# A change to a kernel

A Trainium2 kernel in raw Bass. Each change is traced through the code before it is run; then its result is given, and at the end why.

## The inputs

From the reference program:

~~~python
D_MODEL = 1024
BATCH = 1
SEQ = 256
DEPTH = 1
A_HEADS = 8
A_HEAD_DIM = 64
A_WIDTH = A_HEADS * A_HEAD_DIM
MOBA_BLOCK = 256
MOBA_TOPK = 3
MOBA_Q_CHUNK = 32
B_HEADS = 8
B_NOPE = 64
B_ROPE = 32
B_V = 64
B_WIDTH = B_HEADS * B_V
Q_LORA = 256
KV_LORA = 128
MLA_Q_BLOCK = 128
PEER_HEADS = 8
PEER_NKEYS = 128
PEER_EXPERTS = PEER_NKEYS * PEER_NKEYS
PEER_HALF = 128
PEER_QDIM = 2 * PEER_HALF
PEER_TOPK = 16
PEER_TOKEN_CHUNK = 128
ROPE_THETA = 10000.0
RMS_EPS = 1e-6
IN_WIDTHS = (A_WIDTH, A_WIDTH, A_WIDTH, Q_LORA, KV_LORA, B_ROPE, D_MODEL, D_MODEL)
IN_TOTAL = 3 * A_WIDTH + Q_LORA + KV_LORA + B_ROPE + 2 * D_MODEL
DEPTH_2 = 2
PLE_DIM = 256
N_EVEN = (DEPTH_2 + 1) // 2
N_ODD = DEPTH_2 // 2
A_WIDTH_2 = D_MODEL // 2
A_GROUPS = 4
A_GROUP_DIM = A_WIDTH_2 // A_GROUPS
A_CHUNK = 128
B_HEADS_2 = 4
B_HEAD_DIM = (D_MODEL // 2) // B_HEADS_2
B_WIDTH_2 = B_HEADS_2 * B_HEAD_DIM
B_CONV = 4
B_CHUNK = 64
C_HEADS = 8
C_HEAD_DIM = D_MODEL // (2 * C_HEADS)
Q_BLOCK = 128
def setup_inputs(seed=0):
    out = dict(first_inputs(seed))
    for name, value in second_inputs(seed + 1).items():
        if name != "x":
            out[name + "_2"] = value
    return out
def setup_inputs(seed=0):
    import zlib
    import numpy as np
    out = dict(_drawn_inputs(seed))
    spreads = {}
    factors = {'mix_norm_g': 7.725,
     'q_norm_g': 8.0,
     'kv_norm_g': 8.0,
     'ffn_norm_g': 26.08,
     'gmlp_v_gain_2': 3.643,
     'gdn_a_log_2': 3.092,
     'attn_q_gain_2': 2.991,
     'attn_k_gain_2': 3.301,
     'diff_lambda_2': 5.582,
     'ln_ple_2': 5.002}
    for name, (base, spread) in spreads.items():
        noise = np.random.default_rng([zlib.crc32(name.encode()), seed]).standard_normal(out[name].shape)
        drawn = base * np.exp(spread * noise) if base else spread * noise
        out[name] = __import__('jax').numpy.asarray(drawn.astype(out[name].dtype))
    for name, factor in factors.items():
        out[name] = (out[name] * factor).astype(out[name].dtype)
    return out
~~~

## The kernel

This version passes the check below. Parts that the changes do not touch are left out, as marked.

~~~python
from contextlib import ExitStack
import math
import numpy as np
import concourse.bass as bass
from concourse import mybir
F32 = mybir.dt.float32
F32R = mybir.dt.float32r
BF16 = mybir.dt.bfloat16
FP16 = mybir.dt.float16
U32 = mybir.dt.uint32
I32 = mybir.dt.int32
ACT = mybir.ActivationFunctionType
ALU = mybir.AluOpType
AX_X = mybir.AxisListType.X
P = 128
SEQ, D = 256, 1024
NT = SEQ // P
KD = D // P
# ... lines 19 to 26 left out
PE_H, NKEYS, TOPK = 8, 128, 16
# ... lines 28 to 31 left out
GATE = 2.0 ** 15
# ... lines 33 to 36 left out
RING = 4
AHEAD = 3
# ... lines 39 to 43 left out
R_START, R_QUERY, R_LAST, R_EVEN, R_MLP, R_PLE, R_ODD = 0, 1, 2, 3, (4, 7), (5, 8), 6
# ... lines 45 to 55 left out
R_LAM = R_SG + 128
R_ALOG = R_LAM + 256
# ... lines 58 to 64 stand in the diff
    def rows(name, src, blocks, c0, width):
        first[name] = len(plan)
        plan.extend((src, "row", k, c0, width) for k in blocks)
    def cols(name, src, blocks):
        first[name] = len(plan)
# ... lines 70 to 88 left out
    for layer in range(2):
# ... lines 90 to 98 left out
        for f in range(D_FF // P + 1):
            if f < D_FF // P:
                plan.append((f"w_mlp1_{layer}", "col", f, 0, D))
            if f:
                plan.append((f"w_mlp2_{layer}", "row", f - 1, 0, D))
        rows(f"gate{layer}", f"w_gate_{layer}", range(KD), 0, D)
# ... lines 105 to 120 stand in the diff
LOOPS.update({FIRST[f"mlp{n}"] + MLP_SKIP: MLP_ROUNDS for n in range(2)})
SOLVE = [
# ... lines 123 to 174 left out
def program(nc, ins, out):
    ctx = ExitStack()
    with ctx:
        base = -(-nc.sbuf_base // 32) * 32
        def at(name, offset, shape, dtype=F32):
            return nc.alloc_sbuf_tensor_at(name, shape, dtype, offset=base + offset)
        sems = {}
        def sem(name):
            name = SHARED.get(name, (name, 0))[0]
            if name not in sems:
                sems[name] = ctx.enter_context(nc.semaphore(name))
            return sems[name]
        def upto(name, value):
            return value + SHARED.get(name, (name, 0))[1]
        KB = 1024
        BIG, HT, MISC = 48 * KB, 176 * KB, 192 * KB
        w_raw = at("w_raw", 0, [P, RING, 1024])
        w_hi = at("w_hi", 16 * KB, [P, RING, 1024], F32R)
        w_lo = at("w_lo", 32 * KB, [P, RING, 1024], F32R)
        hT = at("hT", HT, [P, 2, KD, SEQ], F32R)
        hT_hi, hT_lo = hT[:, 0], hT[:, 1]
        misc_at = [MISC]
        def small(name, shape, dtype=F32):
            size = (2 if dtype in (BF16, FP16) else 4) * int(np.prod(shape[1:]))
            t = at(name, misc_at[0], shape, dtype)
            misc_at[0] += -(-size // 32) * 32
            return t
        ident = small("ident", [P, P])
# ... lines 203 to 208 left out
        HOT2 = misc_at[0]
# ... lines 210 to 212 left out
        gH = small("gH", [P, SEQ, 2], FP16)
        HOT1 = misc_at[0]
# ... lines 215 to 222 stand in the diff
        masks = at("masks", GT_AT, [P, 6, P])
        ones = at("ones", HOT2 + 3 * KB + KB // 2, [P, P])
# ... lines 225 to 227 left out
        rstd = small("rstd", [P, 2])
# ... lines 229 to 240 left out
        gc = small("gc", [P, 8])
        egc = small("egc", [P, 8])
# ... lines 243 to 248 stand in the diff
        def big(name, kb, shape, dtype=F32):
            assert kb * KB + 4 * int(np.prod(shape[1:])) <= 128 * KB, name
            return at(name, BIG + int(kb * KB), shape, dtype)
        X = big("X", 120, [P, NT, D])
# ... lines 253 to 277 left out
        sums = big("sums", 119.625, [P, 16, 2])
# ... lines 279 to 285 stand in the diff
        tk_s2 = big("tk_s2", 104, [P, 256])
        tk_v = big("tk_v", 105, [P, NT, 16, TOPK])
        tk_i = big("tk_i", 107, [P, NT, 16, TOPK], U32)
        tk_if = big("tk_if", 109, [P, NT, 16, TOPK])
        tk_bv = big("tk_bv", 111, [P, NT, PE_H, TOPK])
        tk_bp = big("tk_bp", 112, [P, NT, PE_H, TOPK], U32)
        tk_pa = big("tk_pa", 113, [P, 2, NT, PE_H, TOPK], U32)
        tk_pf = big("tk_pf", 115, [P, 2, NT, PE_H, TOPK])
# ... lines 294 to 302 stand in the diff
        RD = big("RD", 93, [P, NT, P])
# ... lines 304 to 359 left out
        p_lo = big("p_lo", 45, [P, 2, SEQ], F32R)
# ... lines 361 to 367 stand in the diff
        norm_banks = [col[0], col[1], mb[0], mb[1]]
# ... lines 369 to 382 left out
        def have_rstd(eng, which, t=NT - 1):
            eng.wait_ge(sem("rstd"), NT * which + t + 1)
# ... lines 385 to 388 left out
        key_bits = acc[0][:, P + SEQ:P + SEQ + NKEYS // 2]
# ... lines 390 to 396 stand in the diff
        rope_ps = [col[1], mb[0]]
        head_r = col[0][:, 0:32]
# ... lines 399 to 425 left out
        def acc_full(eng, g, bank):
            if bank < 3:
                eng.wait_ge(sem("acc_full"), 3 * GROUPS.index(g) + bank + 1)
            else:
                used(eng, last_of[g])
        def used(eng, j, i=0):
            eng.wait_ge(sem(f"used{j % RING}"), upto(f"used{j % RING}", j // RING + i + 1))
        @block.sync
        def _(sp):
            sp.dma_start(X[:, 0, :], x_dram[:, 0, :]).then_inc(sem("x0_in"), 16)
            sp.dma_start(cols[:, :], ins["cols"]).then_inc(sem("cols_in"), 16)
            def load(j, src=None, i=0):
                s = j % RING
                use = j // RING + i
                if j >= RING:
                    sp.wait_ge(sem(f"hi{s}"), upto(f"hi{s}", use))
                    sp.wait_ge(sem(f"lo{s}"), upto(f"lo{s}", use))
# ... lines 443 to 446 left out
                sp.dma_start(dst, src_of(j) if src is None else src).then_inc(sem(f"raw{s}"), 16)
            j = 0
            while j < len(PLAN):
                if j == RING:
                    sp.dma_start(pos_i[:, :], ins["positions"]).then_inc(sem("pos_in"), 16)
                    sp.dma_start(rows_f[:, :], ins["freqs"].to_broadcast([P, N_FREQ])).then_inc(
                        sem("freq_in"), 16)
# ... lines 454 to 466 stand in the diff
                    sp.dma_start(rows[:, :], ins["rows"].to_broadcast([P, R_ALL])).then_inc(
# ... lines 468 to 479 left out
            for b in range(4):
                t, c = b // 2, slice((b % 2) * 512, (b % 2 + 1) * 512)
# ... lines 482 to 488 stand in the diff
            def hi_in(j, i=0):
                pe.wait_ge(sem(f"hi{j % RING}"), upto(f"hi{j % RING}", j // RING + i + 1))
            def lo_in(j, i=0):
                pe.wait_ge(sem(f"lo{j % RING}"), upto(f"lo{j % RING}", j // RING + i + 1))
# ... lines 493 to 495 left out
            def row_chunk(j, i, hi, lo, first, last, freed=None, second_half=None, order=range(NT),
                          bank_free=None, by_half=False, freed_at=lambda t, n: 2 * t + n + 1):
                s = j % RING
                chunk_in(j, i)
                turns = [(t, n) for t in order for n in range(2)]
                if by_half:
                    turns = [(t, n) for n in range(2) for t in order]
                for i, (t, n) in enumerate(turns):
                    if t and n == 0 and second_half:
                        second_half()
                    if bank_free:
                        bank_free(t, n)
                    a, b = splits_of(j)[n]
                    o = acc[2 * t + n][:, 0:b - a]
                    if first and freed:
                        pe.wait_ge(sem(freed), upto(freed, freed_at(t, n)))
                    mm(o, hi(t), w_hi[:, s, a:b], start=first, stop=False)
                    mm(o, hi(t), w_lo[:, s, a:b], start=False, stop=False)
                    m = mm(o, lo(t), w_hi[:, s, a:b], start=False, stop=last)
                    if last and i < 3:
                        m.then_inc(sem("acc_full"), 1)
                m.then_inc(sem(f"used{s}"), 1)
            def row_group(g, freed, hi=None, lo=None, blocks=None, norm=None, before=None,
                          stream=None, last_by_half=False, **chunk):
                j0 = FIRST[g]
                hi = hi or (lambda k: lambda t: hT_hi[:, k, t * P:(t + 1) * P])
                lo = lo or (lambda k: lambda t: hT_lo[:, k, t * P:(t + 1) * P])
# ... lines 523 to 533 left out
            def col_chunk(j, i, bank, norm=None, hi=hT_hi, lo=hT_lo):
                s = j % RING
                chunk_in(j, i)
                wh = w_hi[:, s, :].rearrange("p (k n) -> p k n", k=KD)
                wl = w_lo[:, s, :].rearrange("p (k n) -> p k n", k=KD)
# ... lines 539 to 560 left out
                pe.wait_ge(sem("hT"), KD * norm + k + 1)
# ... lines 562 to 569 left out
            pe.wait_ge(sem("ident"), 2)
# ... lines 571 to 726 left out
            for n in range(16):
# ... lines 728 to 736 left out
                col_chunk(FIRST["query"] + n, 0, n % 2, norm=T_QUERY if n == 0 else None,
                          hi=hq_hi, lo=hq_lo)
                if n in (5, 8, 12):
                    key_scores((5, 8, 12).index(n))
            def u_chunk(q, r):
                n = r * 4 + q
                if not (isinstance(n, int) and n < 2):
                    pe.wait_ge(sem("u_sum"), n - 1)
                slot = (U0 + q) % RING
# ... lines 746 to 758 stand in the diff
                pe.wait_ge(sem("hot"), s + 1)
                if s >= 2:
                    pe.wait_ge(sem("gated"), s - 1)
                for t in range(QUAD):
                    o = mb[s % 2][:, t * P:(t + 1) * P]
# ... lines 764 to 780 stand in the diff
                    pe.wait_ge(sem("qp"), 15)
# ... lines 782 to 797 left out
            for s in range(0, STEPS, 2):
# ... lines 799 to 801 left out
                u_chunk((s + 1) % 4, (HALF + s + 1) // 4)
            v_round(0, first=True)
# ... lines 804 to 809 stand in the diff
            pe.wait_ge(sem("r_diag"), 1)
# ... lines 811 to 849 left out
            def uv_half(k, t):
                j, rows_ = FIRST["uv"] + k, slice(t * P, (t + 1) * P)
# ... lines 852 to 1170 left out
        def _(act):
            f = nc.scalar.activation
            counts = {}
            def then(ins, name):
                counts[name] = counts.get(name, 0) + 1
                ins.then_inc(sem(name), 1)
                act.wait_ge(sem(name), upto(name, counts[name]))
# ... lines 1178 to 1201 left out
                      ACT.Copy, scale=gain_of(turn, k)).then_inc(sem("hT_hi"), 1)
# ... lines 1203 to 1272 left out
            for u in range(A_H + B_H):
# ... lines 1274 to 1278 left out
                f(Pr[:, u % 2, P:3 * P], Sm[:, u % 2, P:3 * P], ACT.Exp, bias=mx[:, u, 1:2],
                  scale=-1.0, accum_out=sums[:, u, 1:2]).then_inc(sem("exp"), 1)
# ... lines 1281 to 1312 left out
            def key_scores(b):
                for t in range(NT):
                    act.wait_ge(sem("scT"), 2 * b + t + 1)
                    f(SC[:, t, 4 * b:4 * b + 4, :].rearrange("p a n -> p (a n)"), mb[t][:, :],
                      ACT.Copy, scale=rstd[:, t:t + 1]).then_inc(sem("sc"), 1)
            for n in range(16):
                if n == 3:
                    for k in range(KD):
                        if k % 2 == 0:
                            act.wait_ge(sem("fullT"), k + 2)
                        f(hT_hi[:, k, :], block_of(T_EXPERTS, k), ACT.Copy).then_inc(
                            sem("hT_hi"), 1)
# ... lines 1325 to 1328 left out
                f(QPT[:, n, :], col[n % 2][:, 0:SEQ], ACT.Copy).then_inc(sem("qp"), 1)
            def u_chunk(q, r):
# ... lines 1331 to 1336 stand in the diff
                tok = slice(QUAD * s, QUAD * s + QUAD)
                gate = mb[s % 2][:, :].rearrange("p (t c) -> p c t", t=QUAD)
                f(act_e[:, known:NKEYS, tok], gate[:, known:NKEYS, :], ACT.Copy).then_inc(
                    sem("gate_kept"), 1)
            def gelu_gated(s):
                n, known = HALF + s, QUAD * (s + 1)
                act.wait_ge(sem("u_sum"), n + 1)
# ... lines 1344 to 1351 stand in the diff
                if q == 1:
# ... lines 1353 to 1357 left out
            for n in range(LOOPED - 4, HALF):
                if n == FILLED_AT - 4:
# ... lines 1360 to 1367 stand in the diff
                split(U0 + HALF + s + AHEAD)
# ... lines 1369 to 1375 stand in the diff
            split(U0 + HALF + STEPS - 1 + AHEAD)
            gelu_gated(STEPS - 1)
            def gated_hi(r, q):
                c = 4 * r + q % 4 if q < 4 else 4 * (r + 1) + q % 4
# ... lines 1380 to 1386 stand in the diff
                    if q < count:
# ... lines 1388 to 1396 stand in the diff
            row_squares("ev_v", (1,))
            split_to(FIRST["zba"] + 7)
# ... lines 1399 to 1407 left out
            for t in range(NT):
                acc_full(act, "zba", 2 * t + 1)
                f(stat[:, 8 * t:8 * t + 8], acc[2 * t + 1][:, 0:8], ACT.Copy,
                  scale=r12[:, t:t + 1]).then_inc(sem("ba"), 1)
            act.wait_ge(sem("sp"), upto("sp", 1))
# ... lines 1413 to 1417 left out
            for t in range(NT):
                acc_full(act, "zba", 2 * t)
                f(Z[:, t, :], acc[2 * t][:, :], ACT.Silu, scale=r12[:, t:t + 1]).then_inc(
# ... lines 1421 to 1425 left out
            act.wait_ge(sem("sp"), upto("sp", 2))
# ... lines 1427 to 1448 left out
            def times_egc(dst, src, ready, name):
                act.wait_ge(sem(ready), upto(ready, 1))
                for t in range(NT):
                    for h in range(G_H):
                        x = f(dst[:, t, h, :], src[:, t, h, :], ACT.Copy,
                              scale=egc[:, 4 * t + h:4 * t + h + 1])
# ... lines 1455 to 1628 left out
        def _(pool):
            g = nc.gpsimd
            counts = {}
            def then(ins, name):
                counts[name] = counts.get(name, 0) + 1
                ins.then_inc(sem(name), 1)
                pool.wait_ge(sem(name), upto(name, counts[name]))
# ... lines 1636 to 1648 left out
            def rest(j, i=0):
                s = j % RING
                pool.wait_ge(sem(f"hi{s}"), upto(f"hi{s}", j // RING + 1 + i))
                if j >= RING:
                    used(pool, j - RING, i)
                w = PLAN[j][4]
                g.tensor_tensor(w_lo[:, s, 0:w], w_raw[:, s, 0:w], w_hi[:, s, 0:w].bitcast(F32),
                                ALU.subtract).then_inc(sem(f"lo{s}"), 1)
            def block_masks():
                pool.wait_ge(sem("gate"), STEPS)
                used(pool, V0 + 1)
                causal_mask(causal1, NEG)
                for c, base in ((0, 0), (1, P), (2, 0)):
                    g.iota(dist[:, c * P:(c + 1) * P], [[-1, P]], base=base, channel_multiplier=1,
                           allow_small_or_imprecise_dtypes=True).then_inc(sem("iota"), 1)
                then(g.memset(ones[:, :], 1.0), "ones")
                def within(m, size):
                    v = masks[:, m, :].rearrange("p (b f) -> p b f", f=size)
                    then(g.memset(masks[:, m, :], 1.0), "masks")
                    then(g.affine_select(out=v, in_=v, compare_op=ALU.is_ge, fill=0.0, base=0,
                                         pattern=[[-size, P // size], [0, size]],
                                         channel_multiplier=1), "masks")
                    then(g.affine_select(out=v, in_=v, compare_op=ALU.is_ge, fill=0.0,
                                         base=size - 1, pattern=[[size, P // size], [0, size]],
                                         channel_multiplier=-1), "masks")
                def triangle(m, base, step, mult):
                    v = masks[:, m, :]
                    then(g.affine_select(out=v, in_=v, compare_op=ALU.is_ge, fill=0.0, base=base,
                                         pattern=[[step, P]], channel_multiplier=mult), "masks")
                for m, size in ((0, 16), (1, 64), (2, 64), (3, 16), (5, 32)):
                    within(m, size)
                triangle(0, -1, -1, 1)
                triangle(1, -1, 1, -1)
                triangle(2, 0, 1, -1)
                then(g.tensor_tensor(masks[:, 4, :], masks[:, 5, :], masks[:, 3, :], ALU.subtract),
# ... lines 1684 to 1689 stand in the diff
                    sem("wst"), 1)
            then(g.memset(minus_half[:, :], -0.5), "half")
            norms = [0]
            def row_rstd():
                for t in range(NT):
# ... lines 1695 to 1698 left out
                    g.tensor_tensor(rstd[:, r], ms[:, r], minus_half[:, r], ALU.pow).then_inc(
                        sem("rstd"), 1)
# ... lines 1701 to 1757 left out
            def delta_and_gmlp_maps():
# ... lines 1759 to 1769 left out
                for t in range(NT):
                    for m in range(M_G):
                        i = 4 * t + m
                        x = UV[:, t, 512 + m * P:512 + (m + 1) * P]
                        last = g.tensor_scalar(x, x, gsum[:, i:i + 1], gvar[:, i:i + 1], ALU.add,
# ... lines 1775 to 1778 left out
                                ALU.mult).then_inc(sem("gv"), 1)
                pool.wait_ge(sem("dec"), 4)
# ... lines 1781 to 1786 stand in the diff
                if j in norm_at:
                    row_rstd()
                if j == FIRST["zba"] + 3:
                    have_rstd(pool, R_LAST)
                    g.tensor_scalar(r12, rstd[:, :], 1.0, None, ALU.mult).then_inc(sem("r1_kept"), 1)
                if j == FIRST["zba"] + 5:
# ... lines 1793 to 1795 left out
                    g.tensor_tensor(r12, r12, rstd[:, :], ALU.mult).then_inc(sem("r12"), 1)
                for layer in range(2):
                    if j == FIRST[f"gate{layer}"]:
                        row_rstd()
                        have_rstd(pool, R_MLP[layer])
# ... lines 1801 to 1807 stand in the diff
                    with pool.Fori(0, LOOPS[j]) as i:
# ... lines 1809 to 1842 left out
        def _(dve):
            v = nc.vector
            counts = {}
            def then(ins, name="dve"):
                counts[name] = counts.get(name, 0) + 1
                ins.then_inc(sem(name), 1)
                dve.wait_ge(sem(name), upto(name, counts[name]))
# ... lines 1850 to 1852 left out
            def over(ap, shape, axis):
                return ap.unsqueeze(axis).to_broadcast(shape)
# ... lines 1855 to 1864 left out
                        dve.wait_ge(sem("hT_hi"), KD * turn + k + 2)
# ... lines 1866 to 1869 left out
                        op0=ALU.mult, op1=ALU.subtract).then_inc(sem("hT"), 1)
# ... lines 1871 to 1896 left out
            def residual(g, old=X, unscale=1.0):
                for t, n, a in banks(g):
                    c = slice(n * 512, (n + 1) * 512)
                    if g.startswith("mlp"):
                        x = v.scalar_tensor_tensor(out=X[:, t, c], in0=a[:, :], scalar=rsq[:, t:t + 1],
                                                   in1=old[:, t, c], op0=ALU.mult, op1=ALU.add)
                    elif unscale != 1.0:
                        x = v.scalar_tensor_tensor(out=X[:, t, c], in0=a[:, :], scalar=unscale,
                                                   in1=old[:, t, c], op0=ALU.mult, op1=ALU.add)
                    else:
                        x = v.tensor_tensor(X[:, t, c], a[:, :], old[:, t, c], ALU.add)
                    x.then_inc(sem("ev_" + g), 1)
# ... lines 1909 to 2035 left out
            gated = {}
# ... lines 2037 to 2075 left out
            for k in range(KD):
                if k % 2 == 0:
                    dve.wait_ge(sem("hT_hi"), KD * T_EXPERTS + k + 2)
                v.tensor_tensor(hT_lo[:, k, :], block_of(T_EXPERTS, k),
                                hT_hi[:, k, :].bitcast(F32), ALU.subtract).then_inc(sem("hT"), 1)
            summed = [0]
            def both_halves():
                n = summed[0]
# ... lines 2084 to 2090 stand in the diff
            def room(columns):
                cost = columns + 230
# ... lines 2093 to 2108 left out
            dve.wait_ge(sem("ev_wout"), upto("ev_wout", 4))
            dve.wait_ge(sem("iota"), 1)
            dve.wait_ge(sem("hT"), KD * (T_EXPERTS + 1))
# ... lines 2112 to 2122 left out
            first = first_ps.rearrange("p (t h a) -> p t h a", t=NT, h=PE_H)
# ... lines 2124 to 2177 left out
            then(v.reciprocal(stat[:, 16:32], stat[:, 16:32]))
            dve.wait_ge(sem("dve"), picked)
# ... lines 2180 to 2185 stand in the diff
            then(v.tensor_scalar(gH[:, :, :], twice(mb[0][:, 0:SEQ]), GATE, None, ALU.mult))
            then(v.scalar_tensor_tensor(out=gL[:, :, :], in0=twice(mb[0][:, 0:SEQ]), scalar=GATE,
# ... lines 2188 to 2216 left out
            def apply_gates(s):
                dve.wait_ge(sem("gate"), s + 1)
                known = HALF + s
# ... lines 2220 to 2222 left out
                dve.wait_ge(sem("gelu"), known)
                e = act_e[:, 0:known, tok]
                v.tensor_tensor(e, gate[:, 0:known, :], e, ALU.mult).then_inc(sem("gated"), 1)
            def merge(s):
                dve.wait_ge(sem("gelu"), HALF + s + 1)
                dve.wait_ge(sem("gate_kept"), s + 1)
                dve.wait_ge(sem("gated"), s + 1)
# ... lines 2230 to 2238 stand in the diff
            gate_hots(0)
            both_halves()
            first_hot(1)
            second_hot(1)
# ... lines 2243 to 2249 stand in the diff
                if s + 2 < STEPS:
# ... lines 2251 to 2253 left out
                if s:
# ... lines 2255 to 2262 stand in the diff
                s = j % RING
                dve.wait_ge(sem(f"hi{s}"), upto(f"hi{s}", j // RING + 1 + i))
# ... lines 2265 to 2280 stand in the diff
            for t in range(NT):
                have_rstd(dve, R_LAST, t)
# ... lines 2283 to 2297 left out
            then(v.tensor_tensor(sp_e, sp_e, sp_x, ALU.min), "sp")
            def softplus():
                dve.wait_ge(sem("sp_exp"), upto("sp_exp", 1))
                then(v.tensor_scalar(sp_u, sp_e, 1.0, None, ALU.add), "sp")
# ... lines 2302 to 2532 left out
            dve.wait_ge(sem("hT"), KD * (T_ODD + 1))
# ... lines 2534 to 2640 left out
def kernel(**inputs):
# ... lines 2642 to 2658 left out
    arrays = {
# ... lines 2660 to 2673 left out
        "w_out": a["w_out"][0],
        "w_query": col_form(a["w_peer_query"][0]),
# ... lines 2676 to 2681 stand in the diff
        "w_out_e": a["w_out_e_2"][0],
        "w_qkv_o": a["w_qkv_o_2"][0],
# ... lines 2684 to 2694 left out
    ins = {k: nc.dram_tensor(f"in_{k}", x.shape, mybir.dt.from_np(x.dtype),
# ... lines 2696 to 2700 left out
~~~

## The check

Each version is built for the chip and then run in the instruction-level simulator with its race detector on. The run must end, and the outputs must be finite and agree with the reference within bounds. A version can fail by a data race, a semaphore race, a deadlock, NaN or inf, wrong values, a read of memory that it has not written, or a refusal by the build. The simulator fills memory that was never written with NaN and refuses most reads of bytes that still belong to an earlier tile.

## Change 1, to the kernel above

~~~diff
--- before.py
+++ after.py
@@ -58,7 +58,12 @@
 R_DT = R_ALOG + 4
 R_ALL = R_DT + 4
 N_FREQ = A_DH // 2 + B_ROPE // 2
-ROWS_OVER = -(-R_ALL // SEQ)
+SPARSE = 32
+DENSE = SEQ - SPARSE
+PARTS = P // SPARSE
+SLOTS = PE_H * TOPK // PARTS
+PACK = 2 * SLOTS + 1
+ROWS_OVER = -(-R_ALL // DENSE)
 OUT_ORDER = [(n, b) for b in range(4) for n in range(2)]
 def chunk_plan():
     plan, first = [], {}
@@ -105,16 +110,22 @@
         rows(f"ple{layer}", f"w_ple_{layer}", range(PLE // P), 0, D)
     return plan, first
 PLAN, FIRST = chunk_plan()
-GROUPS = ["qk", "vc", "ga", "qup", "kvup", "br_a", "br_b", "wout", "v", "zba", "uv", "out_e",
+GROUPS = ["qk", "vc", "ga", "qup", "kvup", "br_a", "br_b", "wout", "zba", "uv", "out_e",
           "mlp0", "gate0", "ple0", "q1", "k1", "mlp1", "gate1", "ple1"]
 U0, V0 = FIRST["u"], FIRST["v"]
-HALF = NKEYS // 2
 LOW_BESIDE = {u: FIRST["gb"] + k for k, u in enumerate((2, 3, 5, 6, 8, 9, 11, 13, 15), 1)}
 QUAD = 4
-BETWEEN = 2180
+BETWEEN = 1910
+STEPS = DENSE // QUAD
+HALF = NKEYS - STEPS
 FILLED_AT = HALF - 4
-STEPS = SEQ // QUAD
 LOOPED = HALF - 4
+DOT_AT = [4 + 60 * j // SLOTS for j in range(SLOTS)]
+WEIGHTS_AT = 68
+ROW_AT = [70 + 54 * j // SLOTS for j in range(SLOTS)]
+TILES_AT = DOT_AT + ROW_AT
+SPARSE_GELU = 17
+POOL_LO = 3
 MLP_SKIP = 3
 MLP_ROUNDS = (D_FF // P - 2) // 2
 LOOPS = {U0: NKEYS // 4, V0: NKEYS // 4}
@@ -215,8 +226,7 @@
         hot1_hi = small("hot1_hi", [P, 2, 4, NKEYS], FP16)
         hot1_lo = small("hot1_lo", [P, 2, 4, NKEYS], FP16)
         key_row = small("key_row", [P, NKEYS], FP16)
-        W0_hi = at("W0_hi", HOT2, [P, 2, SEQ], F32R)
-        W0_lo = at("W0_lo", HOT1, [P, 2, SEQ], F32R)
+        W0 = at("W0", HOT2, [P, 2, 2, DENSE], F32R)
         causal = at("causal", GT_AT, [P, 3 * P])
         causal1 = at("causal1", HOT2 + 2 * KB, [P, 3 * P])
         WST = at("WST", HOT2, [P, M_G, P])
@@ -243,6 +253,10 @@
         gl = small("gl", [P, 16])
         mx1 = small("mx1", [P, 16, 2])
         sum1 = small("sum1", [P, 16, 2])
+        sparse_in = small("sparse_in", [P, PACK])
+        sparse_dot = small("sparse_dot", [P, SLOTS])
+        sparse_w = small("sparse_w", [P, SLOTS])
+        fold = small("fold", [P, SPARSE])
         assert base + misc_at[0] <= nc.sbuf_usable_end, misc_at[0]
         r12 = sum1[:, 0, :]
         rsq = sum1[:, 1, :]
@@ -279,7 +293,7 @@
         M = big("M", 0, [P, NT, D])
         cT_hi = big("cT_hi", 98, [P, 3, SEQ], F32R)
         cT_lo = big("cT_lo", 101, [P, 3, SEQ], F32R)
-        act_e = big("act_e", 0, [P, NKEYS, SEQ])
+        act_e = big("act_e", 0, [P, NKEYS, DENSE])
         QPT = big("QPT", 64, [P, 16, SEQ])
         KST = big("KST", 80, [P, 16, NKEYS])
         SC = big("SC", 88, [P, NT, 16, NKEYS])
@@ -294,9 +308,13 @@
         tk_c = big("tk_c", 117, [P, 256])
         tk_sel = big("tk_sel", 118, [P, 2, NT, PE_H, TOPK])
         tk_e = big("tk_e", 96, [P, PE_H, TOPK, TOPK])
-        W_hi = at("W_hi", HT, [P, 4, SEQ], F32R)
-        W_lo = at("W_lo", HT + 12 * KB, [P, 4, SEQ], F32R)
-        XB = at("XB", HT + 4 * KB, [P, NT, D])
+        W = at("W", HT, [P, 4, 2, DENSE], F32R)
+        expert_rows = [at(f"expert_rows{i}", HT + (8 + 4 * i) * KB, [P, D]) for i in range(2)]
+        sparse_pack = big("sparse_pack", 112, [P, PARTS, PACK])
+        sparse_h = big("sparse_h", 112, [P, D])
+        sparse_sum = big("sparse_sum", 116, [P, D])
+        outT = big("outT", 65, [P, 8, DENSE])
+        outT_lo = big("outT_lo", 73, [P, 8, DENSE])
         rows = big("rows", 0, [P, R_ALL])
         hq_hi = big("hq_hi", 0, [P, KD, SEQ], F32R)
         hq_lo = big("hq_lo", 8, [P, KD, SEQ], F32R)
@@ -361,7 +379,6 @@
         G2 = big("G2", 81, [P, NT, D])
         x_dram = ins["x"].rearrange("(t p) d -> p t d", p=P)
         out_dram = out.rearrange("(t p) d -> p t d", p=P)
-        x_spill = nc.dram_tensor("x_spill", [P, NT * D], F32).ap()
         acc = [ctx.enter_context(nc.psum_tensor(f"acc{i}", [P, 512], F32)) for i in range(4)]
         col = [ctx.enter_context(nc.psum_tensor(f"col{i}", [P, 512], F32)) for i in range(2)]
         mb = [ctx.enter_context(nc.psum_tensor(f"mb{i}", [P, 512], F32)) for i in range(2)]
@@ -390,7 +407,9 @@
         gH_bits, gL_bits = first_ps, acc[1][:, 0:SEQ]
         key_ps, gH_ps, gL_ps = pairs_of(key_bits), pairs_of(gH_bits), pairs_of(gL_bits)
         gelu_ps = [acc[2], acc[3]]
-        sum_ps = [acc[2][:, SEQ:2 * SEQ], acc[3][:, SEQ:2 * SEQ]]
+        sum_ps = [acc[2][:, SEQ:SEQ + DENSE], acc[3][:, SEQ:SEQ + DENSE]]
+        v_bank = acc + col + mb
+        both_of = lambda bank: bank[:, 0:2 * DENSE].rearrange("p (a s) -> p a s", a=2)
         ba = stat[:, 0:16].rearrange("p (t n) -> p t n", t=NT)
         inv1 = stat[:, 8:40].rearrange("p (w t) -> p w t", t=NT)
         turns_ps = col[0][:, 0:4 * N_FREQ].rearrange("p (t a f) -> p t a f", t=NT, a=2)
@@ -454,13 +473,8 @@
                 if j == FIRST["query"] + 5:
                     sp.wait_ge(sem("ev_wout"), upto("ev_wout", 4))
                     sp.dma_start(KST[:, :, :], ins["sub_keys"]).then_inc(sem("keys_in"), 16)
-                if j == FIRST["query"] + 8:
-                    sp.wait_ge(sem("ev_wout"), upto("ev_wout", 4))
-                    sp.dma_start(x_spill, X[:, :, :]).then_inc(sem("x_spilled"), 16)
                 if j == FIRST["zba"]:
                     used(sp, V0 + 1)
-                    sp.wait_ge(sem("x_spilled"), 16)
-                    sp.dma_start(XB[:, :, :], x_spill).then_inc(sem("x_back"), 16)
                     sp.wait_ge(sem("gate"), STEPS)
                     sp.dma_start(WST[:, :, :], ins["gmlp_w"]).then_inc(sem("wst_in"), 16)
                     sp.wait_ge(sem("W_lo"), ROWS_OVER)
@@ -482,7 +496,6 @@
                 sp.wait_ge(sem("x_ple1"), upto("x_ple1", b + 1))
                 sp.dma_start(out_dram[:, t, c], X[:, t, c]).then_inc(sem("stored"), 16)
             sp.wait_ge(sem("stored"), 64)
-            sp.wait_ge(sem("x_spilled"), 16)
         @block.tensor
         def _(pe):
             mm = nc.tensor.matmul
@@ -746,13 +759,13 @@
                 hi_in(U0 + q, r)
                 wh = w_hi[:, slot, :].rearrange("p (k n) -> p k n", k=KD)
                 wl = w_lo[:, slot, :].rearrange("p (k n) -> p k n", k=KD)
-                both = col[q % 2][:, :].rearrange("p (a s) -> p a s", a=2)
+                both = both_of(col[q % 2])
                 for k in range(KD):
-                    mm(both, wh[:, k, :], hT[:, :, k, :], start=k == 0, stop=k == KD - 1,
+                    mm(both, wh[:, k, :], hT[:, :, k, 0:DENSE], start=k == 0, stop=k == KD - 1,
                        skip_group_check=True)
                 lo_in(U0 + q, r)
                 for k in range(KD):
-                    m = mm(both[:, 0, :], wl[:, k, :], hT_hi[:, k, :], start=False,
+                    m = mm(both[:, 0, :], wl[:, k, :], hT_hi[:, k, 0:DENSE], start=False,
                            stop=k == KD - 1, skip_group_check=True)
                 m.then_inc(sem(f"used{slot}"), 1)
             def gates(s):
@@ -764,17 +777,65 @@
                     mm(o, hot2[:, s % 2, t, :], hot1_hi[:, s % 2, t, :], start=True, stop=False)
                     m = mm(o, hot2[:, s % 2, t, :], hot1_lo[:, s % 2, t, :], start=False, stop=True)
                 m.then_inc(sem("gate"), 1)
+            def bank_ready(b):
+                if b in (6, 7):
+                    pe.wait_ge(sem("gated"), STEPS)
+                elif b in (4, 5):
+                    pe.wait_ge(sem("u_sum"), NKEYS - 5 + b)
+                elif b in (2, 3):
+                    pe.wait_ge(sem("u_gated"), STEPS - 3 + b)
+            def v_chunk(q, r, first=False, last=False):
+                n = r * 4 + q
+                opening, closing = first and q == 0, last and q == 3
+                slot = (V0 + q) % RING
+                gated = W0[:, q, :, :] if first and q < 2 else W[:, q, :, :]
+                pe.wait_ge(sem("W_hi"), n + 1)
+                pe.wait_ge(sem("W_lo"), n + 1)
+                hi_in(V0 + q, r)
+                if closing:
+                    lo_in(V0 + q, r)
+                def wide(b):
+                    mm(both_of(v_bank[b]), w_hi[:, slot, b * P:(b + 1) * P], gated, start=opening,
+                       stop=closing, skip_group_check=True)
+                def narrow(b):
+                    return mm(v_bank[b][:, 0:DENSE], w_lo[:, slot, b * P:(b + 1) * P], gated[:, 0, :],
+                              start=False, stop=closing, skip_group_check=True)
+                if closing:
+                    for b in range(8):
+                        wide(b)
+                        m = narrow(b)
+                        if b < 7:
+                            m.then_inc(sem("v_full"), 1)
+                else:
+                    for b in (6, 7, 4, 0, 1, 2, 5, 3) if opening else range(8):
+                        if opening:
+                            bank_ready(b)
+                        wide(b)
+                    lo_in(V0 + q, r)
+                    for b in range(8):
+                        m = narrow(b)
+                m.then_inc(sem(f"used{slot}"), 1)
             def v_round(r, first=False, last=False):
                 for q in range(4):
-                    n = r * 4 + q
-                    hi, lo = (W0_hi, W0_lo) if first and q < 2 else (W_hi, W_lo)
-                    pe.wait_ge(sem("W_hi"), n + 1)
-                    pe.wait_ge(sem("W_lo"), n + 1)
-                    row_chunk(V0 + q, r, lambda t: hi[:, q, t * P:(t + 1) * P],
-                              lambda t: lo[:, q, t * P:(t + 1) * P],
-                              first and q == 0, last and q == 3,
-                              second_half=(lambda: pe.wait_ge(sem("u_gated"), STEPS))
-                              if first and q == 0 else None)
+                    v_chunk(q, r, first, last)
+            def expert_sums():
+                def turn_out(t, n):
+                    wide_ = P if t == 0 else P - SPARSE
+                    for b in range(4):
+                        m = pe.transpose(acc[2 * t + n][0:wide_, b * P:(b + 1) * P],
+                                         outT[:, 4 * n + b, t * P:t * P + wide_], ident[:, :])
+                    return m
+                pe.wait_ge(sem("out_sum"), 4)
+                turn_out(0, 0).then_inc(sem("outX"), 1)
+                pe.wait_ge(sem("fold"), 1)
+                pe.wait_ge(sem("tile_used"), 2 * SLOTS)
+                for n in range(2):
+                    mm(acc[2 + n][P - SPARSE:P, :], fold[:, :], sparse_sum[:, n * 512:(n + 1) * 512],
+                       start=True, stop=True, skip_group_check=True)
+                pe.wait_ge(sem("out_sum"), 8)
+                turn_out(0, 1).then_inc(sem("outX"), 1)
+                turn_out(1, 0).then_inc(sem("outX"), 1)
+                turn_out(1, 1).then_inc(sem("outX"), 1)
             block_in(T_EXPERTS, KD - 1)
             for q in range(4):
                 if q == 0:
@@ -804,6 +865,7 @@
             with pe.Fori(1, NKEYS // 4 - 1) as r:
                 v_round(r)
             v_round(NKEYS // 4 - 1, last=True)
+            expert_sums()
             raw_T(T_EVEN, "ev_v")
             row_group("zba", "ev_v", norm=T_EVEN)
             pe.wait_ge(sem("ones"), 1)
@@ -1331,6 +1393,19 @@
                 split(U0 + q + AHEAD, r)
                 act.wait_ge(sem("u_sum"), r * 4 + q + 1)
                 f(act_e[:, r * 4 + q, :], sum_ps[q % 2], ACT.Gelu).then_inc(sem("gelu"), 1)
+            def sparse_inputs():
+                act.wait_ge(sem("packed"), 1)
+                for g in range(PARTS):
+                    nc.scalar.dma_start(sparse_in[g * SPARSE:(g + 1) * SPARSE, :],
+                                        sparse_pack[P - SPARSE:P, g, :]).then_inc(
+                        sem("sparse_in"), 16)
+            def sparse_tokens():
+                act.wait_ge(sem("sparse_in"), 16 * PARTS)
+                for g in range(PARTS):
+                    nc.scalar.dma_start(sparse_h[g * SPARSE:(g + 1) * SPARSE, :],
+                                        X[P - SPARSE:P, 1, :]).then_inc(sem("sparse_h"), 16)
+                nc.scalar.dma_start(sparse_sum[:, :], ins["ffn_row"].to_broadcast([P, D])).then_inc(
+                    sem("sparse_h"), 16)
             def keep_gates(s):
                 act.wait_ge(sem("gate"), s + 1)
                 known = HALF + s
@@ -1344,8 +1419,8 @@
                 if s >= 2:
                     act.wait_ge(sem("u_gated"), s - 1)
                 x = f(gelu_ps[s % 2][:, 0:known], sum_ps[s % 2][:, 0:known], ACT.Gelu)
-                if known < SEQ:
-                    x = f(act_e[:, n, known:SEQ], sum_ps[s % 2][:, known:SEQ], ACT.Gelu)
+                if known < DENSE:
+                    x = f(act_e[:, n, known:DENSE], sum_ps[s % 2][:, known:DENSE], ACT.Gelu)
                 x.then_inc(sem("gelu"), 1)
             assert done[0] == U0 + AHEAD
             for q in range(4):
@@ -1360,8 +1435,11 @@
                     act.wait_ge(sem("best"), upto("best", 1))
                     f(tk_bv[:, :, :, :], tk_bv[:, :, :, :], ACT.Exp).then_inc(sem("best_exp"), 1)
                 u_chunk(n % 4, n // 4)
-            act.wait_ge(sem("x_spilled"), 16)
             for s in range(STEPS - 1):
+                if s == 2:
+                    sparse_inputs()
+                if s == 6:
+                    sparse_tokens()
                 keep_gates(s)
                 if s:
                     gelu_gated(s - 1)
@@ -1369,7 +1447,7 @@
             keep_gates(STEPS - 1)
             gelu_gated(STEPS - 2)
             def first_hi(q):
-                f(W0_hi[:, q, :], act_e[:, q, :], ACT.Copy).then_inc(sem("W_hi"), 1)
+                f(W0[:, q, 0, :], act_e[:, q, :], ACT.Copy).then_inc(sem("W_hi"), 1)
             act.wait_ge(sem("gated"), STEPS)
             first_hi(0)
             first_hi(1)
@@ -1380,7 +1458,7 @@
                 q, n = q % 4, r if q < 4 else r + 1
                 if not (isinstance(c, int) and c < 4):
                     used(act, V0 + q, n - 1)
-                f(W_hi[:, q, :], act_e[:, c, :], ACT.Copy).then_inc(sem("W_hi"), 1)
+                f(W[:, q, 0, :], act_e[:, c, :], ACT.Copy).then_inc(sem("W_hi"), 1)
             def v_round(r, count=4):
                 for q in range(4):
                     split(V0 + q + AHEAD, r)
@@ -1388,9 +1466,21 @@
                         gated_hi(r, q + 2)
             act.wait_ge(sem("u_gated"), STEPS)
             v_round(0)
-            with act.Fori(1, NKEYS // 4 - 1) as r:
+            with act.Fori(1, SPARSE_GELU) as r:
+                v_round(r)
+            act.wait_ge(sem("tile_used"), SLOTS)
+            f(sparse_w[:, :], sparse_dot[:, :], ACT.Gelu,
+              scale=sparse_in[:, 2 * SLOTS:PACK]).then_inc(sem("sparse_act"), 1)
+            with act.Fori(SPARSE_GELU, NKEYS // 4 - 1) as r:
                 v_round(r)
             v_round(NKEYS // 4 - 1, count=2)
+            for b in range(8):
+                if b < 7:
+                    act.wait_ge(sem("v_full"), b + 1)
+                else:
+                    used(act, V0 + NKEYS - 1)
+                f(outT_lo[:, b, :], v_bank[b][:, DENSE:2 * DENSE], ACT.Copy).then_inc(
+                    sem("out_lo"), 1)
             done[0] = FIRST["zba"] + AHEAD
             row_squares("ev_v", (0,))
             turned(T_EVEN)
@@ -1684,6 +1774,7 @@
                      "masks")
                 then(g.tensor_tensor(masks[:, 5, :], ones[:, :], masks[:, 5, :], ALU.subtract),
                      "masks")
+            def spatial_mask():
                 pool.wait_ge(sem("wst_in"), 16)
                 g.affine_select(out=WST[:, :, :], in_=WST[:, :, :], compare_op=ALU.is_ge, fill=0.0,
                                 base=0, pattern=[[0, M_G], [1, P]], channel_multiplier=-1).then_inc(
@@ -1781,6 +1872,27 @@
                 g.tensor_tensor(heads(decQ), heads(decAT),
                                 masks[:, 2, :].unsqueeze(1).to_broadcast([P, 8, P]),
                                 ALU.mult).then_inc(sem("dec_q"), 1)
+            def expert_tile(i):
+                j, name = i % SLOTS, "u_rows" if i < SLOTS else "expert_v"
+                if i >= 2:
+                    pool.wait_ge(sem("tile_used"), i - 1)
+                g.indirect_dma_start(
+                    expert_rows[i % 2][:, :], None, ins[name],
+                    bass.IndirectOffsetOnAxis(ap=sparse_in[:, j:j + 1].bitcast(U32), axis=0)).then_inc(
+                    sem(f"tile_in{i % 2}"), 16)
+            def value_stage():
+                pool.wait_ge(sem("sparse_in"), 16 * PARTS)
+                used(pool, U0 + NKEYS - 1)
+                expert_tile(0)
+                expert_tile(1)
+                block_masks()
+                for n in range(NKEYS):
+                    if n % 4 == POOL_LO:
+                        rest(V0 + POOL_LO + AHEAD, n // 4)
+                    for i in range(2 * SLOTS - 2):
+                        if TILES_AT[i] == n:
+                            expert_tile(i + 2)
+                spatial_mask()
             norm_at = [FIRST[name] + 3 for name in ("qk", "query", "zba", "gate0", "q1", "gate1")]
             j = 1
             while j < len(PLAN):
@@ -1801,7 +1913,7 @@
                         g.tensor_tensor(rsq, rstd[:, :], rstd[:, :], ALU.mult).then_inc(
                             sem("rsq"), 1)
                 if j == V0 + AHEAD:
-                    block_masks()
+                    value_stage()
                     j = FIRST["zba"] + AHEAD
                     continue
                 if j in LOOPS and j != V0:
@@ -2084,7 +2196,8 @@
                 used(dve, U0 + n)
                 if n >= 2:
                     dve.wait_ge(sem("gelu"), n - 1)
-                v.tensor_reduce(sum_ps[n % 2], col[n % 2][:, :].rearrange("p (a s) -> p s a", a=2),
+                v.tensor_reduce(sum_ps[n % 2],
+                                col[n % 2][:, 0:2 * DENSE].rearrange("p (a s) -> p s a", a=2),
                                 AX_X, ALU.add).then_inc(sem("u_sum"), 1)
                 summed[0] += 1
             spent = [0]
@@ -2180,6 +2293,18 @@
             then(v.tensor_tensor(bv, bv, over(stat[:, 16:32], [P, 16, TOPK], 2), ALU.mult), "picks")
             while summed[0] < FILLED_AT:
                 both_halves()
+            top = slice(P - SPARSE, P)
+            key_of = [tk_sel[top, m, 1, :, :].rearrange("p h k -> p (h k)").rearrange(
+                "p (g s) -> p g s", g=PARTS) for m in range(2)]
+            then(v.scalar_tensor_tensor(out=sparse_pack[top, :, 0:SLOTS].bitcast(U32), in0=key_of[0],
+                                        scalar=float(NKEYS), in1=key_of[1], op0=ALU.mult,
+                                        op1=ALU.add))
+            then(v.tensor_copy(sparse_pack[top, :, SLOTS:2 * SLOTS],
+                               tk_bv[top, 1, :, :].rearrange("p h k -> p (h k)").rearrange(
+                                   "p (g s) -> p g s", g=PARTS)))
+            have_rstd(dve, R_QUERY)
+            then(v.tensor_copy(sparse_pack[top, :, 2 * SLOTS:PACK],
+                               over(rstd[top, 1:2], [SPARSE, PARTS, 1], 1)), "packed")
             dve.wait_ge(sem("pk_T"), upto("pk_T", 1))
             def twice(m):
                 return over(m, [P, SEQ, 2], 2)
@@ -2230,9 +2355,9 @@
                 e = act_e[:, HALF + s, 0:QUAD * (s + 1)]
                 v.tensor_tensor(e, gelu_ps[s % 2][:, 0:QUAD * (s + 1)], e, ALU.mult).then_inc(
                     sem("u_gated"), 1)
-            def gated_lo(c, q, hi=W_hi, lo=W_lo):
+            def gated_lo(c, q, pair=W):
                 dve.wait_ge(sem("W_hi"), c + 1)
-                v.tensor_tensor(lo[:, q, :], act_e[:, c, :], hi[:, q, :].bitcast(F32),
+                v.tensor_tensor(pair[:, q, 1, :], act_e[:, c, :], pair[:, q, 0, :].bitcast(F32),
                                 ALU.subtract).then_inc(sem("W_lo"), 1)
             first_hot(0)
             second_hot(0)
@@ -2243,7 +2368,6 @@
             gate_hots(1)
             while summed[0] < HALF:
                 both_halves()
-            dve.wait_ge(sem("x_spilled"), 16)
             for s in range(STEPS):
                 if s:
                     both_halves()
@@ -2255,8 +2379,8 @@
                     merge(s - 1)
                 if s + 2 < STEPS:
                     gate_hots(s + 2)
-            gated_lo(0, 0, W0_hi, W0_lo)
-            gated_lo(1, 1, W0_hi, W0_lo)
+            gated_lo(0, 0, W0)
+            gated_lo(1, 1, W0)
             both_halves()
             merge(STEPS - 1)
             def weight_lo(j, i):
@@ -2265,16 +2389,55 @@
                 used(dve, j - RING, i)
                 v.tensor_tensor(w_lo[:, s, :], w_raw[:, s, :], w_hi[:, s, :].bitcast(F32),
                                 ALU.subtract).then_inc(sem(f"lo{s}"), 1)
-            with dve.Fori(0, NKEYS // 4 - 1) as r:
-                for q in range(4):
-                    gated_lo(r * 4 + q + 2, (q + 2) % 4)
+            def sparse_ready():
+                dve.wait_ge(sem("sparse_h"), 16 * (PARTS + 1))
+                then(v.tensor_tensor(sparse_h[:, :], sparse_h[:, :], sparse_sum[:, :], ALU.mult))
+                v.tensor_reduce(fold[:, :], ident[:, :].rearrange("p (g m) -> p m g", g=PARTS), AX_X,
+                                ALU.add).then_inc(sem("folds"), 1)
+                dve.wait_ge(sem("folds"), 1)
+                v.tensor_scalar(fold[:, :], fold[:, :], GATE, None, ALU.mult).then_inc(
+                    sem("fold"), 1)
+            def expert_tile(i):
+                j, rows_ = i % SLOTS, expert_rows[i % 2]
+                dve.wait_ge(sem(f"tile_in{i % 2}"), 16 * (i // 2 + 1))
+                if i < SLOTS:
+                    x = v.tensor_tensor_reduce(rows_[:, :], rows_[:, :], sparse_h[:, :], 1.0, 0.0,
+                                               ALU.mult, ALU.add, sparse_dot[:, j:j + 1])
+                elif j == 0:
+                    x = v.tensor_scalar(sparse_sum[:, :], rows_[:, :], sparse_w[:, 0:1], None,
+                                        ALU.mult)
+                else:
+                    dve.wait_ge(sem("tile_used"), i)
+                    x = v.scalar_tensor_tensor(out=sparse_sum[:, :], in0=rows_[:, :],
+                                               scalar=sparse_w[:, j:j + 1], in1=sparse_sum[:, :],
+                                               op0=ALU.mult, op1=ALU.add)
+                x.then_inc(sem("tile_used"), 1)
+            for n in range(NKEYS):
+                r, q = n // 4, n % 4
+                if n + 2 < NKEYS:
+                    gated_lo(n + 2, (n + 2) % 4)
+                if q != POOL_LO:
                     weight_lo(V0 + q + AHEAD, r)
-            for q in range(4):
-                if q < 2:
-                    gated_lo(NKEYS - 2 + q, q + 2)
-                weight_lo(V0 + q + AHEAD, NKEYS // 4 - 1)
-            dve.wait_ge(sem("x_back"), 16)
-            residual("v", XB, 1.0 / GATE)
+                if n == 1:
+                    sparse_ready()
+                if n == WEIGHTS_AT:
+                    dve.wait_ge(sem("sparse_act"), 1)
+                    then(v.tensor_tensor(sparse_w[:, :], sparse_w[:, :], sparse_in[:, SLOTS:2 * SLOTS],
+                                         ALU.mult))
+                for i in range(2 * SLOTS):
+                    if TILES_AT[i] == n:
+                        expert_tile(i)
+            for b in range(8):
+                dve.wait_ge(sem("out_lo"), b + 1)
+                v.tensor_tensor(outT[:, b, :], v_bank[b][:, 0:DENSE], outT_lo[:, b, :],
+                                ALU.add).then_inc(sem("out_sum"), 1)
+            for t in range(NT):
+                for n in range(2):
+                    dve.wait_ge(sem("outX"), 2 * t + n + 1)
+                    c = slice(n * 512, (n + 1) * 512)
+                    v.scalar_tensor_tensor(out=X[:, t, c], in0=acc[2 * t + n][:, :],
+                                           scalar=1.0 / GATE, in1=X[:, t, c], op0=ALU.mult,
+                                           op1=ALU.add).then_inc(sem("ev_v"), 1)
             dve.wait_ge(sem("ev_v"), upto("ev_v", 4))
             turned(T_EVEN)
             dve.wait_ge(sem("rows_in"), 16)
@@ -2676,6 +2839,8 @@
         "sub_keys": keys.transpose(3, 0, 1, 2).reshape(P, 16, NKEYS),
         "expert_u": col_form(a["peer_expert_u"][0].T),
         "expert_v": a["peer_expert_v"][0],
+        "u_rows": a["peer_expert_u"][0],
+        "ffn_row": a["ffn_norm_g"],
         "w_in_e": w_in_e,
         "w_qkv_e": col_form(w_in_e[:, 1024:2560]),
         "gmlp_w": a["gmlp_ws_2"][0].transpose(2, 0, 1),
~~~

### Trace

**1. Hunks in order.**
- Constants: DENSE 224, PARTS 4, SLOTS 32, PACK 65, STEPS 56, HALF 72, FILLED_AT = LOOPED = 68. "v" leaves GROUPS.
- SBUF: W0 and W pair hi/lo. New `sparse_*`, `fold`, `expert_rows`, `outT`, `outT_lo`. The spill and XB go.
- SP: spill, reload and their waits go.
- PE: u chunks use 448 columns; `v_chunk` fills eight banks transposed; `expert_sums` is new.
- ACT: `sparse_inputs`, `sparse_tokens`, one Gelu between loops, `out_lo` copies.
- Pool: `expert_tile` gathers, `value_stage`, `spatial_mask`.
- DVE: packing, tile arithmetic, 3 of 4 `weight_lo`, final sums.
- Host: `u_rows`, `ffn_row`.

**2. act_e.** 128 × 224 × 4 = 114688 B, exactly 112 KB. X at 120 KB is no longer covered, so does dropping the spill lose X? `sparse_h` is 112–116, `sparse_sum` 116–120, `tk_sel` 118–120. X stays whole. Chunks 0–71 end at 63 KB, below QPT at 64. `keep_gates(0)` first touches row 127, over `tk_bv`; it waits for gate 1, which needs hot 1, traced on DVE after packing.

**3. Triangle of steps.** s=0: `keep_gates` stores rows 72–127, tokens 0–3; `merge(0)` takes row 72, tokens 0–3. s=55: row 127, tokens 0–223, known = 224, so the second Gelu is skipped. 72 % 4 = 0 keeps `(s+1) % 4` equal to the chunk's q, and `sum_ps` parity agrees.

**4. Packing.** `top` is partitions 96–127, tile 1: tokens 224–255. The index is key0·128+key1 into U32, below 16384, exact in fp32. `sparse_pack` is 1040 B from 112 KB, over `tk_bp` and 16 B of `tk_pa`, both inputs of the already finished selection as far as printed. Each write uses `then`; "packed" follows all three. Four DMAs give 64 on `sparse_in`; ACT and Pool both wait for 64. `sparse_h` overlays the pack, and `sparse_tokens` waits for that 64 first. Its five DMAs total 80 = 16·(PARTS+1), the value `sparse_ready` awaits.

**5. W0 and causal1.** W0 is 2·2·224·4 = 3584 B from HOT2; causal1 starts at HOT2+2048 and ends at +3584. Does the mask overwrite W0 while PE reads it? `block_masks` still has `used(pool, V0 + 1)`, and chunks V0 and V0+1 are the only readers of W0. `ones` starts at +3584. W0 may cover hot2 and gate halves; `first_hi` waits for gated 56, beyond the last hot and gate matmul.

**6. W and expert_rows.** W takes HT to +7168; rows start at +8 KB and end at +16 KB. Pool waits `used(pool, U0 + NKEYS - 1)` before its gathers, so hT is dead. ACT's first W write follows `u_gated` 56.

**7. Opening banks.** mb (6,7): gated 56, plus W_hi 1. ACT's strict FIFO puts the W_hi copy after `keep_gates(55)`. col: u_sum 127 for bank 4 (chunk 126, col0), 128 for bank 5. acc2: u_gated 55 is s=54, parity 0; acc3: 56. acc0/acc1 hold gate data read only for hots, finished before the last gate. Could the waits cycle? The last `both_halves` needs W_hi 2 and gelu 126; ACT supplies both without PE's V work. `merge(55)` needs gelu 128, which needs u_sum 128. No cycle.

**8. Accumulation.** `wide` with start opens each bank once; 448 fp32 fit 512. `narrow` adds to columns 0–223. Halves are hi·hi+lo·hi and hi·lo, summed later. At closing, v_full 1–7 follow banks 0–6 and `used` covers bank 7.

**9. Split of w_lo.** Pool prepares V0–V0+2, DVE V0+3,4,5, Pool V0+6, repeating. Both wait for hi and `used(j-4)`. At n=127 Pool handles V0+130 with the V width; stale words in a ring slot are initialized. Moving `spatial_mask` behind the loop keeps Pool from holding back w_lo for SP's WST load.

**10. Gather pace.** Tile i waits tile_used i−1: buffer i−2 consumed. Tile 2 is issued at Pool n=4, consumed at DVE n=4+120//32=7. Tile 31 is issued at n=58, consumed at 62. Tile 32 is issued at 60, used at 70. Tile 63 is issued at ROW_AT[29]=118, used at 122. Each parity semaphore has one DMA in flight. DVE awaits 16·(i//2+1).

**11. ACT pause.** After r=16 ACT has produced W_hi 70. DVE reaches n=62 needing only W_hi 65, so tile_used 32 arrives. DVE at n=68 needs W_hi 71, produced after the Gelu. Split of V0+70 needs used V0+66: W_lo 67 at DVE n=64, w_lo from Pool n=63. Nothing closes a loop.

**12. Sparse arithmetic.** Gelu(rstd·dot) times `tk_bv`; sparse_w is written under `then` before n=70. Later tiles wait tile_used i before reading sparse_sum. `fold[p,m]` is GATE where p % 32 = m, matching `sparse_in` rows g·32+m, and 1/GATE undoes it.

**13. Output.** ACT reads bank b, then `out_lo`, then DVE: different banks at any time. `outT_lo` covers 73–80 KB, `outT` 65–72, act_e rows long consumed, since v_full implies W_lo 128. out_sum 4 frees acc0–3. The fold matmul writes partitions 96–127; the Trainium skill's TensorE page, "What picks the tile position", allows output starts at 0/32/64/96. Transposes for t=1 write 96 rows, and by the skill's PSUM page a first_mm clears bits only over written quadrants, never data, so the folded rows survive. outX 1–4 match `2*t+n+1`. out_sum 8 already frees col and mb for `raw_T`, and ev_v then shows the new X written. acc_full is neither raised nor counted for "v".

**14. rows over act_e.** ROWS_OVER now divides by 224, so W_lo still covers each overwritten chunk.

**15. Space and hidden lines.** Small tiles grow 288+3·128 = 672 B; the total cannot be formed, nor the semaphore count. `room` with BETWEEN 1910 is left out: whether "best" still precedes ACT's n=64 cannot be traced. GT_AT is also unseen.

**16. Weighing.** No printed line yields a fault. The riskiest new access is the first write of the opened banks 2–7 beside ACT and DVE, closed by `bank_ready` and the W_hi wait. Remaining risk is misc space, the unseen `room` pacing and builder acceptance of the 32-row fold matmul and `tensor_tensor_reduce`. The forecast is a pass.

Verdict before the run: it passes the check (chance of passing: 75 in 100).

### Result

The version passed the check. It also gave the right result on a Trainium2 chip.

## Why change 1 passed

A near version deadlocked:

~~~text
DeadlockException: Deadlock detected!
simulate(): machine quiescent with 26 timeline(s) still parked — deadlock:
  core 0 I-12861: parked on SemWait { wait: SyncWait { sync_type: semaphore, id: 156, ant_name: Some("W_hi"), wait_mode: sem_ge_imm, wait_value: Some(10), wait_reg: None }, receive_overhead_ns: 7 }
  core 0 I-14495: parked on SemWait { wait: SyncWait { sync_type: semaphore, id: 111, ant_name: Some("lo1"), wait_mode: sem_ge_reg, wait_value: None, wait_reg: Some("SP_tmp_478") }, receive_overhead_ns: 0 }
[cut]
~~~

From that version to this one:

~~~diff
--- before.py
+++ after.py
@@ -1775,4 +1775,5 @@
                 then(g.tensor_tensor(masks[:, 5, :], ones[:, :], masks[:, 5, :], ALU.subtract),
                      "masks")
+            def spatial_mask():
                 pool.wait_ge(sem("wst_in"), 16)
                 g.affine_select(out=WST[:, :, :], in_=WST[:, :, :], compare_op=ALU.is_ge, fill=0.0,
@@ -1892,4 +1893,5 @@
                         if TILES_AT[i] == n:
                             expert_tile(i + 2)
+                spatial_mask()
             norm_at = [FIRST[name] + 3 for name in ("qk", "query", "zba", "gate0", "q1", "gate1")]
             j = 1
~~~

The easiest place to break is Pool's new double role. In the kernel before the change, `block_masks` could block on `wst_in`, because DVE's `weight_lo` made every low half left in the V stage. Now Pool makes every fourth one, `rest(V0 + POOL_LO + AHEAD, n // 4)`, and issues the gathers.

SP issues the WST load only at `j == FIRST["zba"]`, after all V loads, and each `load` waits for the `lo` of the slot's previous user. In the near version `wst_in` was awaited inside `block_masks()`, before Pool's loop. The cycle is: Pool waits for WST, SP waits for a `lo`, and only Pool can raise it.

The message fits. `lo1` is awaited through `SP_tmp_478`, likely SP loading V0+10, which needs the low half of V0+6 from Pool's n=3. ACT's split of V0+10 then likely lacks its raw data and stops before `gated_hi` for chunk 9. `W_hi` stays at 9, and the instruction waiting for 10 is likely DVE's `gated_lo(9, 1)` at n=7 (PE's chunk 9 would ask for the same value). `spatial_mask()` after the loop removes the edge from Pool to SP. The rule comes from the code: a queue runs its waits in order, so a wait must not precede the work that its own fulfilment needs.

The trace in hindsight. Step 9 decided it: "Moving `spatial_mask` behind the loop keeps Pool from holding back w_lo for SP's WST load" is the edge that the near version closed into a cycle. Step 16 ranked the opened PSUM banks as riskier.

Step 5 is false in "the only readers of W0": `gated_lo(0, 0, W0)` and `gated_lo(1, 1, W0)` also read its high halves on DVE. They finish before PE's chunks, so `used(pool, V0 + 1)` still protects it.

Steps 11 (`split`) and 15 (`room`, GT_AT, the space total) rested on left-out lines, as did part of step 4. The pass settles the builder's acceptance of the space, the fold matmul and `tensor_tensor_reduce`, and that the pacing ends. The chip gave the right result too.

To carry over. When an engine takes over part of a ring's refill work, list each wait already on its queue ahead of that work and trace whether the awaited DMA is issued only after the ring has advanced.
